# A change to a kernel

A Trainium2 kernel in raw Bass. Each change is traced through the code before it is run; then its result is given, and at the end why.

## The inputs

From the reference program:

~~~python
D_MODEL = 1024
BATCH = 1
SEQ = 512
DEPTH = 1
DEC_BATCH = 8
DEC_SEQ = 1
PAST_LEN = 4096
PAGE_SIZE = 128
D_MIX = D_MODEL
C_CONV = D_MIX // 2
C_SSM = D_MIX - C_CONV
CONV_WIDTH = 31
SSM_GROUP = 16
SSM_GROUPS = C_SSM // SSM_GROUP
SSM_STATE = 64
PEER_HEADS = 8
N_KEYS = 128
N_EXPERTS = N_KEYS * N_KEYS
PEER_TOPK = 16
D_KEY = 128
PEER_BLOCK = 128
EPS = 1e-6
DT_MIN = 1e-3
DT_MAX = 1e-1
kernel_name = "hybrid_conv_s5_peer_adaln_step"
~~~

The reference program's inputs, by name, type and shape:

~~~text
x_prompt: float32 [1, 512, 1024]
x_sample: float32 [8, 1, 1024]
state_conv: float32 [1, 8, 30, 512]
state_ssm_re: float32 [1, 8, 32, 64]
state_ssm_im: float32 [1, 8, 32, 64]
c_prompt: float32 [1, 1024]
c_sample: float32 [8, 1024]
norm1_g: float32 [1, 1024]
norm2_g: float32 [1, 1024]
w_ada: float32 [1, 1024, 6144]
b_ada: float32 [1, 6144]
w_in: float32 [1, 1024, 1536]
conv_w: float32 [1, 31, 512]
conv_b: float32 [1, 512]
conv_ln_g: float32 [1, 512]
conv_ln_b: float32 [1, 512]
ssm_lambda_re: float32 [1, 32, 64]
ssm_lambda_im: float32 [1, 32, 64]
ssm_log_dt: float32 [1, 32]
ssm_b_re: float32 [1, 32, 64, 16]
ssm_b_im: float32 [1, 32, 64, 16]
ssm_c_re: float32 [1, 32, 16, 64]
ssm_c_im: float32 [1, 32, 16, 64]
ssm_d: float32 [1, 512]
ssm_w_glu: float32 [1, 512, 512]
w_out: float32 [1, 1024, 1024]
peer_w_q: float32 [1, 1024, 1024]
peer_keys: float32 [1, 8, 2, 128, 64]
peer_u: float32 [1, 16384, 1024]
peer_v: float32 [1, 16384, 1024]
final_norm_g: float32 [1024]
w_ada_final: float32 [1024, 2048]
b_ada_final: float32 [2048]
~~~

## The kernel

This version passes the check below. Parts that the changes do not touch are left out, as marked.

~~~python
from contextlib import ExitStack
import concourse.bass as bass
from concourse import mybir
F32 = mybir.dt.float32
F32R = mybir.dt.float32r
U32 = mybir.dt.uint32
I32 = mybir.dt.int32
ALU = mybir.AluOpType
ACT = mybir.ActivationFunctionType
AX = mybir.AxisListType
P = 128
D = 1024
KD = D // P
TP, TS = 512, 8
T = TP + TS
L = 8
NC = TP // L
HALVES = ((0, TP // 2), (TP // 2, T))
CC = 512
CT = CC // P
CW = 31
SG, SQ, SN = 32, 16, 64
ST = SG * SN // P
HEADS, NK, TOPK, DK = 8, 128, 16, 64
# ... lines 25 to 27 left out
TILES = ((0, 128), (128, 256), (256, 384), (384, 452), (452, 520))
NTT = len(TILES)
EPS = 1e-6
NRAW = 4
RAW = 1024
JB = 8
NB = NK // JB
# ... lines 35 to 38 left out
NG = T - ND
NGT = 4
NGG = NG // NGT
NGA = GT // NGT
# ... lines 43 to 45 left out
GATE0 = 38
GATE1 = GATE0 + 74
GCH = 119
# ... lines 49 to 54 stand in the diff
SH1, SC1, G1, SH2, SC2, G2, SHF, SCF = (8 * i for i in range(8))
INV2PI = 0.15915494309189535
TWO_PI_HI = 6.28125
# ... lines 58 to 63 left out
NEG = -3.0e38
PAIR = 16
def ada(pair, first, last):
# ... lines 67 to 82 stand in the diff
NSP = len(SPLIT)
FSP = {_kind: [STREAM[_n][0] for _n in SPLIT].index(_kind) for _kind in ("in", "out", "q")}
assert NSP % 2 == 0
assert NPRE % NRAW == 0
FIRST = {}
for _n, (_kind, _f) in enumerate(STREAM):
    FIRST.setdefault(_kind, _n)
def after(eng, sem, value):
    if isinstance(value, int) and value <= 0:
        return
    eng.wait_ge(sem, value)
def build(nc, dr, out):
    with ExitStack() as base:
        def sb(stack, name, shape, dt=F32):
            return stack.enter_context(nc.sbuf_tensor(name, shape, dt))
        def sem(name):
            return base.enter_context(nc.semaphore(name))
        hd = nc.dram_tensor("act_spill", [NK, P, T], F32, kind="Internal").ap()
        gpd = nc.dram_tensor("gate_spill", [NB, P, NGS, JB * GBLK], F32, kind="Internal").ap()
        vrd = nc.dram_tensor("v_rows", [P * NK, D], F32, kind="Internal").ap()
        ud = nc.dram_tensor("u_shuffle", [SG, SQ, L, NC], F32, kind="Internal").ap()
# ... lines 104 to 107 left out
        bada = sb(base, "bada_sb", [P, NMOD])
        ngain = sb(base, "ngain_sb", [P, 3, KD])
# ... lines 110 to 112 left out
        rstd = sb(base, "rstd", [P, T])
# ... lines 114 to 118 left out
        ps = base.enter_context(nc.psum_tensor("ps", [P, 8, 512], F32))
        with ExitStack() as s5:
            with ExitStack() as lo_:
                h1lo = sb(lo_, "h1_lo", [P, KD, T], F32R)
                mixlo = sb(lo_, "mixin_lo", [P, KD, T], F32R)
            h1 = sb(s5, "h1", [P, KD, T])
            mixin = sb(s5, "mixin", [P, KD, T])
            uT = sb(s5, "uT", [P, CT, T])
            FO = sb(s5, "FO", [P, 2, ST, L, SQ])
            with ExitStack() as sp_:
                hlm = sb(sp_, "hlm", [P, 2, 2, RAW], F32R)
                rhi = sb(sp_, "rows_hi", [P, KD, T], F32R)
            ET = sb(s5, "ET", [P, 2, ST, P])
            Tm = sb(s5, "Tm", [P, SG, P])
            sb(s5, "rows_hi_end", [P, 64])
            cv = sb(s5, "conv_out", [P, CT, T])
            U = sb(s5, "U", [P, SG, NC + 2 * TS])
            S = sb(s5, "S", [P, 2, ST, NC + TS])
            ssp = sb(s5, "ssp", [P, 2, ST])
            hc = sb(s5, "hc", [P, CT, CW - 1 + TP])
            stc = sb(s5, "stc_sb", [P, CT, TS, CW])
            cw = sb(s5, "cw_sb", [P, CT, CW])
            cvec = sb(s5, "cvec_sb", [P, 4, CT])
            cT = sb(s5, "cT_sb", [P, KD, 1 + TS])
            par = sb(s5, "par_sb", [P, 3, ST])
            bm = sb(s5, "bm_sb", [P, 2, ST, SQ])
            cm = sb(s5, "cm_sb", [P, 2, ST, SQ])
            h0 = sb(s5, "h0_sb", [P, 2, ST, TS])
# ... lines 147 to 170 left out
        with ExitStack() as tk:
            hl = sb(tk, "hl", [P, 2, 2, RAW], F32R)
# ... lines 173 to 179 left out
            with ExitStack() as tp:
# ... lines 181 to 205 left out
                sc = sb(tp, "sc", [P, NTT, 2 * HEADS, NK])
# ... lines 207 to 219 left out
        s_small = sem("small_inputs_loaded")
# ... lines 221 to 230 left out
        s_rstd = sem("rstd_ready")
# ... lines 232 to 237 left out
        s_win = sem("input_projection_ready")
# ... lines 239 to 265 left out
        s_cn = sem("conv_normed")
        s_hcm = sem("conv_rows_ready")
        s_h1s = sem("h1_samples_split_hi")
        s_h1l = sem("h1_split_lo")
        s_rh = sem("rows_split_hi")
        s_rl = sem("rows_split_lo")
        s_mix = sem("mix_product_ready")
        s_x1 = sem("residual_updated")
        s_xs = sem("samples_gated_product")
        s_keys = sem("keys_loaded")
# ... lines 276 to 281 stand in the diff
        s_exi = sem("softmax_exponents_in")
        s_exo = sem("softmax_exponents_out")
# ... lines 284 to 287 left out
        s_hi = sem("weight_tile_hi")
        s_lo = sem("weight_tile_lo")
# ... lines 290 to 298 left out
        s_w = sem("weighted_activation")
        s_wh = sem("weighted_activation_hi")
        s_wl = sem("weighted_activation_lo")
# ... lines 302 to 308 stand in the diff
        s_io = sem("iota_in_psum")
        s_go = sem("gathered_rows_copied")
# ... lines 311 to 316 left out
        for kind, _ in STREAM:
# ... lines 318 to 320 left out
            else:
                USED.append(({"ada": s_mod, "glu": s_glu}[kind], counted[kind]))
# ... lines 323 to 347 left out
        def size(t):
            return TILES[t][1] - TILES[t][0]
# ... lines 350 to 352 left out
        def natural(rows):
            return rows.rearrange("p (c i) -> p i c", i=L)
        SQ_BEFORE = {"rms1": 0, "conv": KD, "rms2": KD + CT, "final": 2 * KD + CT}
        SQU_BEFORE = {"rms1": 0, "conv": KD - 1, "rms2": KD + CT - 2, "final": 2 * KD + CT - 3}
        STAT = {"rms1": 1, "mean": 2, "conv": 3, "rms2": 4, "final": 5}
        RSTD = {"rms1": 1, "conv": 2, "rms2": 3, "final": 4}
        APPLY = {"rms1": 0, "rms2": 1, "final": 2}
        @block.sync
        def _(sp):
            def load(n):
                kind, f = STREAM[n]
                if n >= NRAW:
                    sp.wait_ge(*USED[n - NRAW])
                w = 512 if kind == "glu" else RAW
                sp.dma_start(raw[:, n % NRAW, 0:w], dr["w_" + kind][f]).then_inc(s_raw[n % NRAW], 16)
# ... lines 368 to 373 stand in the diff
                load(n)
                if n == FIRST["q"] + 1:
                    sp.wait_ge(s_Y, CT)
                    sp.dma_start(keys[:], dr["keys"]).then_inc(s_keys, 16)
            for m in range(NRAW):
                sp.wait_ge(*USED[NPRE - NRAW + m])
                sp.dma_start(raw[:, m, :], dr["u"][m]).then_inc(s_raw[m], 16)
            def peer_tile(n):
                sp.dma_start(raw[:, n % NRAW, :], dr["u"][n] if n < NK else dr["v"][n - NK])\
                    .then_inc(s_raw[n % NRAW], 16)
            def v_rows(n):
                b, q = divmod(n, KD)
                dst = vrd.rearrange("(i n) d -> i n d", n=NK)[:, b * JB:(b + 1) * JB, q * P:(q + 1) * P]
                sp.dma_start(dst, dr["v"][n].rearrange("p (j d) -> p j d", d=P)).then_inc(s_vrow, 16)
            def load_gates(b):
                sp.dma_start(GBP[b % 2][:, :, :, :].rearrange("p k j t -> p (k j t)"),
                             gpd[b].rearrange("p k n -> p (k n)")).then_inc(s_gl[b % 2], 16)
            def load_act(j):
                sp.dma_start(hring[:, j % 4, :], hd[j][:, 0:ND]).then_inc(s_hl[j % 4], 16)
            stored = 0
            for m in range(NK):
                sp.wait_ge(s_wlo, 2 * (m + 1))
                peer_tile(m + NRAW)
                sp.wait_ge(s_act, NTT + m + 1)
                sp.dma_start(hd[m], actr[:, m % HR, :]).then_inc(s_hst[m % HR], 16)
                for n in range(9 * m // 8, min(9 * (m + 1) // 8, NK)):
                    v_rows(n)
                while GBLK * (stored + 1) <= tokens_before(m):
                    sp.wait_ge(s_gev, SELC + GPB * (stored + 1))
# ... lines 403 to 406 left out
                if m == PRE:
                    for i in range(HR):
                        sp.wait_ge(s_hst[i], 16 * (m // HR))
                    for i in range(2):
                        sp.wait_ge(s_gst[i], 16 * ((NGS + 1 - i) // 2))
                    for j in range(4):
                        load_act(j)
                if m == PRE + 1:
                    load_gates(0)
                if m == PRE + 2:
                    load_gates(1)
                for j in H_AT.get(m - PRE, ()):
                    sp.wait_ge(s_w, j - 3)
                    load_act(j)
            for i in range(HR):
                sp.wait_ge(s_hst[i], 16 * NK // HR)
            for mm in range(NK):
                n = NK + mm
                if n + NRAW < 2 * NK:
                    lows_ready(sp, n, 2)
                    peer_tile(n + NRAW)
                if mm + 12 < NK:
# ... lines 429 to 437 stand in the diff
                sp.dma_start(out["y"][:, k], yo[:, k, :]).then_inc(s_out, 16)
            sp.wait_ge(s_out, 16 * KD)
        @block.gpsimd
        def _(pool):
# ... lines 442 to 449 left out
            pool.memset(XR[:, :, L:2 * L - 1, :], 0.0)
            pool.memset(XI[:, :, L:2 * L - 1, :], 0.0)
            pool.memset(Cbd[:], 0.0)
            pool.memset(U[:, :, NC:NC + 2 * TS], 0.0)
# ... lines 454 to 458 left out
            def split_lo(k, ring):
                pool.wait_ge(s_hi, k + 1)
                pool.tensor_tensor(ring[:, k % 2, 1, :], raw[:, SPLIT[k] % NRAW, :], ring[:, k % 2, 0, :].bitcast(F32),
                                   ALU.subtract).then_inc(s_lo, 1)
            def load_chunk_rows(i):
# ... lines 464 to 467 left out
                else:
                    dst, src = U[P - SQ:P, :, NC + TS:NC + 2 * TS], usd
                pool.dma_start(dst, src.rearrange("g q c -> q g c")).then_inc(s_ul, 16)
            for t in range(CT):
                pool.wait_ge(s_uev, t + 1)
                pool.dma_start(ud.rearrange("(t g) q i c -> t (g q) (i c)", t=CT)[t], uT[:, t, 0:TP]).then_inc(s_ush, 16)
                pool.dma_start(usd.rearrange("(t g) q s -> t (g q) s", t=CT)[t], uT[:, t, TP:T]).then_inc(s_ush, 16)
            pool.wait_ge(s_ush, 16 * 2 * CT)
            pool.wait_ge(s_const, 1)
            for i in range(L + 2):
                load_chunk_rows(i)
            pool.wait_ge(s_hc, CT)
            pool.dma_start(out["conv_p"], hc[:, :, TP:TP + CW - 1]).then_inc(s_os, 16)
            for c in range(CT):
                pool.dma_start(out["conv_s"][:, c], stc[:, c, :, 1:CW]).then_inc(s_os, 16)
# ... lines 483 to 485 left out
            for k in range(2, KD):
                split_lo(FSP["out"] + k, hlm)
            def low_half(n, half):
                c = slice(512 * half, 512 * half + 512)
                pool.wait_ge(s_whi, 2 * n + half + 1)
# ... lines 491 to 502 stand in the diff
                    after(pool, s_vd, g - VG + 1)
                pool.indirect_dma_start(vring[:, g % VG, c, :], None, vrd,
                                        bass.IndirectOffsetOnAxis(ap=idv[:, tok:tok + 1], axis=0))\
                    .then_inc(s_gv[g % VG], 16)
            for k in range(FSP["q"], NSP):
                split_lo(k, hl)
# ... lines 509 to 515 left out
            for i in range(HR):
                pool.wait_ge(s_hst[i], 16 * NK // HR)
            gather_acts(0)
# ... lines 519 to 535 stand in the diff
            act.wait_ge(s_trig_in, 1)
            act.activation(K[:, 12:14, :], K[:, 10:12, :], ACT.Sin).then_inc(s_trig, 1)
            def modulation_rows(pair):
                act.wait_ge(s_mod, PAIR * (pair + 1))
                after(act, s_adt, pair)
                act.activation(adaR[:], ps[:, 6, :], ACT.Copy).then_inc(s_ade, 1)
            def split_hi(k, ring):
                n_ = SPLIT[k] if k < NSP else NPRE + k - NSP
                act.wait_ge(s_raw[n_ % NRAW], 16 * (n_ // NRAW + 1))
                act.activation(ring[:, k % 2, 0, :], raw[:, n_ % NRAW, :], ACT.Copy).then_inc(s_hi, 1)
# ... lines 546 to 550 left out
            def root(norm):
                act.wait_ge(s_rec, RSTD[norm])
                act.activation(rstd[:], rstd[:], ACT.Sqrt).then_inc(s_rstd, 1)
            def shifts(norm, dst, first):
                for k in range(KD):
                    act.wait_ge(s_hs, APPLY[norm] * (KD + 1) + k + 2)
                    act.activation(dst[:, k, 0:TP], dst[:, k, 0:TP], ACT.Identity,
                                   bias=mods[:, first + k, 0:1]).then_inc(s_h, 1)
# ... lines 559 to 561 left out
            modulation_rows(0)
            act.wait_ge(s_hs, 1)
            act.activation(rhi[:, :, TP:T], h1[:, :, TP:T], ACT.Copy).then_inc(s_h1s, 1)
            for k in range(KD):
                act.wait_ge(s_hs, k + 2)
                act.activation(rhi[:, k, 0:TP], h1[:, k, 0:TP], ACT.Identity,
                               bias=mods[:, SH1 + k, 0:1]).then_inc(s_h, 1)
                if k in (2, 5):
                    split_hi(FSP["in"] + k // 3, hlm)
            for t in range(CT):
                act.wait_ge(s_win, t + 1)
                split_hi(FSP["in"] + t + 2, hlm)
                for h, (a, b) in enumerate(HALVES):
                    last = act.activation(uT[:, t, a:b], ps[:, in_bank(t) + h, 0:b - a], ACT.Copy)
                last.then_inc(s_uev, 1)
            for t in range(CT):
                for w in (CT + 2 * t, CT + 2 * t + 1):
                    act.wait_ge(s_win, w + 1)
                    if w + 2 < 3 * CT:
                        split_hi(FSP["in"] + w + 2, hlm)
                after(act, s_hc, t)
# ... lines 583 to 590 stand in the diff
                if e < 4:
                    dst, src = Kt[:, e, :], src[:, 0:MQ]
                elif e < 12:
                    dst = ET[:, (e - 4) // 4, 4 * (e % 4):4 * (e % 4) + 4, :].rearrange("p t n -> p (t n)")
                else:
                    n4, ih = divmod(e - 12, 2)
                    dst = Tm[:, 8 * n4:8 * n4 + 8, 64 * ih:64 * ih + 64].rearrange("p g (i q) -> p i g q", q=SQ)
                    src = src.rearrange("p (i g q) -> p i g q", i=4, g=8)
                act.activation(dst, src, ACT.Copy).then_inc(s_prepe, 1)
            act.wait_ge(s_V, 1)
            for a in range(2):
                for b in range(3):
# ... lines 603 to 608 stand in the diff
                act.activation(Ysb[:, b].rearrange("p i (g h q) -> p g h i q", h=2, q=SQ)[:, :, g2],
                               ps[0:NC + TS, 4 * g2 + b, :].rearrange("p (g i q) -> p g i q", g=4, i=L),
                               ACT.Copy).then_inc(s_Ye, 1)
            def gelu_y(t):
                act.wait_ge(s_yt, t + 1)
                for h in range(2):
                    act.activation(yT[:, t, h * 256:(h + 1) * 256].rearrange("p (i c) -> p i c", i=4),
                                   ps[:, 4 * h + t, 0:4 * (NC + TS)].rearrange("p (i c) -> p i c", i=4)[:, :, 0:NC],
                                   ACT.Gelu_apprx_tanh)
                act.activation(yT[:, t, TP:T], ps[:, t, NC:NC + TS], ACT.Gelu_apprx_tanh).then_inc(s_z, 1)
# ... lines 619 to 623 left out
            gelu_y(CT - 1)
            for t in range(CT):
                act.wait_ge(s_glu, t + 1)
# ... lines 627 to 647 stand in the diff
                    split_hi(FSP["out"] + k + 2, hlm)
                act.wait_ge(s_x1, k + 1)
# ... lines 650 to 659 stand in the diff
            for k in range(KD):
                act.wait_ge(s_hs, KD + 1 + k + 2)
                act.activation(h2[:, 0, k, 0:TP], h2f[:, k, 0:TP], ACT.Identity,
                               bias=mods[:, SH2 + k, 0:1]).then_inc(s_h, 1)
            def peer_hi(n, half):
# ... lines 665 to 669 left out
                act.activation(hl[:, n % 2, 0, c], raw[:, n % NRAW, c], ACT.Copy).then_inc(s_whi, 1)
            modulation_rows(3)
            for k in range(KD):
                act.wait_ge(s_q, k + 1)
                if k + 2 < KD:
                    split_hi(FSP["q"] + k + 2, hl)
                else:
                    peer_hi(k + 2 - KD, 0)
                    peer_hi(k + 2 - KD, 1)
                for h, (a, b) in enumerate(HALVES):
                    last = act.activation(qT[:, k, a:b], ps[:, 2 * (k % 2) + h, 0:b - a], ACT.Copy)
# ... lines 681 to 687 stand in the diff
                last.then_inc(s_act, 1)
            def final_squares(q):
                act.wait_ge(s_x1, NK + q + 1)
# ... lines 691 to 693 left out
            def activation(m):
                act.wait_ge(s_ph, 2 * (m + 1))
                after(act, s_hst[m % HR], 16 * (m // HR))
                for h, (a, b) in enumerate(HALVES):
                    last = act.activation(actr[:, m % HR, a:b], ps[:, 2 * (m % 2) + h, 0:b - a], ACT.Gelu_apprx_tanh)
                last.then_inc(s_act, 1)
            def exponents(first, last, done):
                act.wait_ge(s_exi, done)
                n = size(first)
                act.activation(selv[0:n, first:last, 2, :], expo[0:n, first:last, :], ACT.Exp).then_inc(s_exo, 1)
            def gate_copy(g):
                step, i = divmod(g, GPB)
# ... lines 706 to 708 left out
                act.activation(stage[:, step % 2, :, 4 * i:4 * i + 4].rearrange("p j t -> p t j"),
                               ps[:, 4 + g % 2, :].rearrange("p (t j) -> p t j", t=4), ACT.Copy).then_inc(s_gev, 1)
            def weighted_hi(j):
                act.wait_ge(s_w, j + 1)
                if j % JB == 0 and j >= JB:
                    act.wait_ge(s_ph, 2 * (NK + JB * (j // JB - 1)))
                act.activation(WHL[j // JB % 2][:, 0, j % JB, :], wf[:, j % 2, :], ACT.Copy).then_inc(s_wh, 1)
            copied = 0
            for m in range(NK):
# ... lines 718 to 728 left out
                if m == GATE0 - 1:
                    act.wait_ge(s_selp, 1)
                    for kind in range(3):
                        act.activation(selT[:, kind, 0:ND], ps[:, 4 + kind, 0:ND], ACT.Copy).then_inc(s_gev, 1)
                if m == GCH - 3:
                    exponents(TPD, NTT, 2)
                if m == GCH - 1:
                    act.wait_ge(s_selp, 2)
                    act.activation(selT[:, :, ND:T], ps[:, 4:7, 0:NG], ACT.Copy).then_inc(s_gev, 1)
                for j in W_AT.get(m - PRE, ()):
                    weighted_hi(j)
            for mm in range(NK):
# ... lines 741 to 745 left out
                if mm in SET_END:
# ... lines 747 to 749 left out
                    act.activation(gout[:], ps[:, b:b + 2, :].rearrange("p a n -> p (a n)"), ACT.Copy).then_inc(s_go, 1)
# ... lines 751 to 756 left out
        def _(dve):
# ... lines 758 to 786 left out
            dve.wait_ge(s_small, 16 * NSMALL)
# ... lines 788 to 842 left out
            def split_lo(k):
                dve.wait_ge(s_hi, k + 1)
                dve.tensor_tensor(hlm[:, k % 2, 1, :], raw[:, SPLIT[k] % NRAW, :], hlm[:, k % 2, 0, :].bitcast(F32),
                                  ALU.subtract).then_inc(s_lo, 1)
# ... lines 847 to 851 left out
            def modulations(pair):
                dve.wait_ge(s_adt, pair + 1)
                cols = ps[:, 7, :].rearrange("p (j g s) -> p g j s", j=4, g=4)[:, :, :, 0:1 + TS]
                f0 = PAIR * pair
                dve.tensor_tensor(mods[:, f0:f0 + PAIR, :].rearrange("p (g j) s -> p g j s", g=4), cols,
                                  bada[:, f0:f0 + PAIR].rearrange("p (g j o) -> p g j o", g=4, o=1).broadcast_to(
                                      [P, 4, 4, 1 + TS]), ALU.add).then_inc(s_mods, 1)
                dve.wait_ge(s_mods, pair + 1)
# ... lines 860 to 862 left out
            def reciprocals(norm, width):
                dve.wait_ge(s_stat, STAT[norm])
                for h, (a, b) in enumerate(HALVES):
                    last = dve.tensor_scalar(rstd[:, a:b], ps[:, 4 + h, 0:b - a], 1.0 / width, EPS, ALU.mult, ALU.add)
                link(last)
                dve.reciprocal(rstd[:], rstd[:]).then_inc(s_rec, 1)
            def variance(norm, width):
                reciprocals(norm, width)
                dve.wait_ge(s_rstd, RSTD[norm])
# ... lines 872 to 882 left out
            for g2 in range(2):
                rows = slice(64 * g2, 64 * g2 + 64)
                dve.tensor_copy(Cbd[rows, 0, :, g2, :], cm[rows, 0])
                dve.tensor_scalar(Cbd[rows, 1, :, g2, :], cm[rows, 1], -1.0, None, ALU.mult).then_inc(s_Xr, 1)
# ... lines 887 to 891 left out
            dve.wait_ge(s_rstd, RSTD["rms1"])
# ... lines 893 to 899 left out
            for q in range(KD):
                dve.wait_ge(s_h, q + 1)
                dve.scalar_tensor_tensor(h1lo[:, q, 0:TP], h1[:, q, 0:TP], mods[:, SH1 + q, 0:1],
                                         rhi[:, q, 0:TP].bitcast(F32), ALU.add, ALU.subtract).then_inc(s_h1l, 1)
# ... lines 904 to 907 left out
            dve.tensor_tensor(XI[:, :, 0:L, :], XI[:, :, 0:L, :], xt, ALU.add).then_inc(s_Xr, 1)
# ... lines 909 to 916 left out
            def conv_rows(t):
                dve.wait_ge(s_win, CT + 2 * t + 2)
# ... lines 919 to 928 left out
            def conv_taps(count, tiles):
                for _ in range(count):
                    t = min(tiles, key=lambda u: taps[u])
                    w = taps[t]
                    if w == CW:
                        return
                    if w == 0:
                        dve.wait_ge(s_hc, t + 1)
                        ins = dve.tensor_scalar(cv[:, t, 0:TP], hc[:, t, 0:TP], cw[:, t, 0:1], cvec[:, 0, t:t + 1],
                                                ALU.mult, ALU.add)
                    else:
                        dve.wait_ge(s_cv, tapped_at[t])
                        ins = dve.scalar_tensor_tensor(cv[:, t, 0:TP], hc[:, t, w:w + TP], cw[:, t, w:w + 1], cv[:, t, 0:TP],
                                                       ALU.mult, ALU.add)
                    ins.then_inc(s_cv, 1)
                    taps[t] += 1
                    tapped_at[t] = sum(taps)
            conv_rows(0)
            conv_taps(4, (0,))
            split_lo(FSP["in"] + 8)
            conv_taps(6, (0,))
            split_lo(FSP["in"] + 9)
            conv_rows(1)
            conv_taps(4, (0, 1))
            split_lo(FSP["in"] + 10)
            conv_taps(6, (0, 1))
            split_lo(FSP["in"] + 11)
# ... lines 956 to 962 stand in the diff
            dve.wait_ge(s_prepe, 4)
# ... lines 964 to 969 stand in the diff
            dve.wait_ge(s_hc, CT)
            for t in range(CT):
                last = dve.tensor_tensor(prod[:, t], stc[:, t],
                                         cw[:, t, :].rearrange("p (o w) -> p o w", o=1).broadcast_to([P, TS, CW]), ALU.mult)
            link(last)
            link(dve.tensor_reduce(cv[:, :, TP:T], prod, AX.X, ALU.add))
            link(dve.tensor_tensor(cv[:, :, TP:T], cv[:, :, TP:T],
                                   cvec[:, 0, :].rearrange("p (t o) -> p t o", o=1).broadcast_to([P, CT, TS]), ALU.add))
            dve.memset(R[:, 0, :, 0:1], 1.0)
            link(dve.memset(R[:, 1, :, 0:1], 0.0))
            for i in range(6):
# ... lines 981 to 986 stand in the diff
            tt(wt[:], vi, R[:, 1], ALU.mult)
            tt(W2[:, 0], W2[:, 0], wt[:], ALU.add)
# ... lines 989 to 991 left out
            link(dve.tensor_copy(wt[:], per_state(MAG8, NC)))
            link(dve.memset(wt[:, :, 0:1], 0.0))
# ... lines 994 to 999 stand in the diff
            tt(ssp[:, 0, :], V[:, 0, :, NC - 1], wt[:, :, NC - 1], ALU.subtract)
            dve.tensor_tensor(V[:, 1, :, 0:NC], W2[:, 0], R[:, 1], ALU.mult)
            tt(wt[:], W2[:, 1], R[:, 0], ALU.mult)
            tt(S[:, 1, :, 1:NC], V[:, 1, :, 0:NC - 1], wt[:, :, 0:NC - 1], ALU.add)
            dve.tensor_tensor(ssp[:, 1, :], V[:, 1, :, NC - 1], wt[:, :, NC - 1], ALU.add)
            dve.tensor_copy(S[:, :, :, NC:NC + TS], h0[:]).then_inc(s_S, 1)
            conv_taps(CT * CW, tuple(range(CT)))
# ... lines 1007 to 1030 stand in the diff
            def residual(f, first_gate, done):
                q, gate, bank = x[:, f, :], mods[:, first_gate + f, :], 2 * (f % 2)
                dve.tensor_tensor(smalls[:, f, :], ps[:, bank + 1, 256:256 + TS], gate[:, 1:1 + TS],
# ... lines 1034 to 1038 left out
                dve.tensor_tensor(q[:, TP:T], q[:, TP:T], smalls[:, f, :], ALU.add).then_inc(s_x1, 1)
# ... lines 1040 to 1042 left out
            modulations(2)
            gain(1, SC2)
            variance("rms2", D)
# ... lines 1046 to 1048 left out
            dve.tensor_tensor(h2[:, 1, :, TP:T], h2f[:, :, TP:T], h2[:, 0, :, TP:T].bitcast(F32), ALU.subtract)\
                .then_inc(s_h2l, 1)
            for q in range(KD):
                dve.wait_ge(s_h, KD + q + 1)
                dve.scalar_tensor_tensor(h2[:, 1, q, 0:TP], h2f[:, q, 0:TP], mods[:, SH2 + q, 0:1],
                                         h2[:, 0, q, 0:TP].bitcast(F32), ALU.add, ALU.subtract).then_inc(s_h2l, 1)
# ... lines 1055 to 1065 stand in the diff
                c = slice(NGT * g, NGT * (g + 1))
                dve.tensor_tensor(Wd[:, g % 2, :, g % NGA], ga[:, c], selT[:, 2, ND + NGT * g:ND + NGT * (g + 1)],
                                  ALU.mult).then_inc(s_wd, 1)
            def select(t, passed):
                nt = size(t)
# ... lines 1071 to 1077 left out
                for h in range(HEADS):
                    for s in range(2):
                        top16(v16[A, h, s, :], i16[A, h, s, :], sc[A, t, 2 * h + s, :], NK)
# ... lines 1081 to 1164 left out
            def weigh(j):
# ... lines 1166 to 1170 left out
                dve.tensor_tensor(wf[:, j % 2, :].rearrange("p (k t) -> p k t", t=GBLK),
                                  hring[:, j % 4, :].rearrange("p (k t) -> p k t", t=GBLK),
                                  GBP[b % 2][:, :, jj, :], ALU.mult).then_inc(s_w, 1)
# ... lines 1174 to 1229 left out
        def _(pe):
            def tile(n_):
                pe.wait_ge(s_raw[n_ % NRAW], 16 * (n_ // NRAW + 1))
            def modulation_rows(pair, first, last_):
                for q in range(first, last_):
                    if q == 0:
                        after(pe, s_mods, pair)
                    for c in range(2):
                        n_ = STREAM.index(("ada", PAIR * pair + KD * c + q))
                        tile(n_)
                        for h in range(2):
                            g = 32 * (2 * c + h)
                            last = pe.matmul(ps[g:g + 32, 6, :], sil[:, q, :], raw[:, n_ % NRAW, h * 512:(h + 1) * 512],
                                             start=q == 0, stop=q == KD - 1)
                        last.then_inc(s_mod, 1)
            def modulation_columns(pair):
                pe.wait_ge(s_ade, pair + 1)
                for j in range(4):
                    last = pe.transpose(ps[:, 7, j * P:(j + 1) * P], adaR[:, j * P:(j + 1) * P], ident[:])
                last.then_inc(s_adt, 1)
# ... lines 1250 to 1255 left out
            def split_dense(kind, ring, rows, taken, sem_, then=lambda t: None):
                for t in range(3 * CT if kind == "in" else KD):
                    k = FSP[kind] + t
                    pe.wait_ge(s_lo, k + 1)
                    if kind == "in":
                        if 3 <= t < 7:
                            pe.wait_ge(s_uev, t - 2)
                        elif t >= 7:
                            pe.wait_ge(s_hc, (t - 5) // 2)
                    elif t >= 2:
                        pe.wait_ge(taken, t - 1)
                    if kind == "out" and t >= 3:
                        sum_squares("rms2", t - 3)
                    bank = in_bank(t) if kind == "in" else 2 * (t % 2)
                    for i, q in enumerate(K_ORDER[kind]):
                        if kind == "out" and t == 0 and (i == 0 or i >= CT):
                            pe.wait_ge(s_rl, max(1, i - CT + 2))
                        if kind != "out" and t == 0:
                            pe.wait_ge(s_h1l if kind == "in" else s_h2l, i + 2)
                        for w, r in PASSES:
                            for h, (a, b) in enumerate(HALVES):
                                last = pe.matmul(ps[:, bank + h, 0:b - a], ring[:, k % 2, w, q * P:(q + 1) * P],
                                                 rows[r][:, q, a:b], start=i == 0 and (w, r) == (0, 0),
                                                 stop=i == KD - 1 and (w, r) == (1, 0))
                    last.then_inc(sem_, 1)
                    then(t)
# ... lines 1282 to 1294 left out
            pe.wait_ge(s_sil, 1)
            modulation_rows(0, 0, KD // 2)
            pe.wait_ge(s_const, 1)
# ... lines 1298 to 1309 stand in the diff
            for e in range(20):
                if e >= 2:
# ... lines 1312 to 1319 left out
                elif e < 12:
                    for j in range(4):
                        last = pe.transpose(ps[:, bank, j * P:(j + 1) * P],
                                            X[(e - 4) // 4][:, 4 * (e % 4) + j, 0:L, :].rearrange("p m q -> p (m q)"), ident[:])
                else:
                    n4, ih = divmod(e - 12, 2)
                    pe.wait_ge(s_dg, n4 + 1)
                    for j in range(4):
# ... lines 1328 to 1333 stand in the diff
            for t in range(ST):
                for g in range(2):
                    for a in range(2):
                        c = (t % 6) * (NC + 2 * TS)
# ... lines 1338 to 1350 stand in the diff
                pe.wait_ge(s_Ye, 2 * t + 2)
                for i in range(L):
                    n = NC + TS if i == 0 else NC
                    c = (i % 4) * (NC + TS)
                    last = pe.transpose(ps[:, 4 * (i // 4) + t, c:c + n], Ysb[0:n, t, i, :], ident[0:n, 0:n])
                last.then_inc(s_yt, 1)
            for t in range(ST):
                for a in range(2):
                    for g in range(2):
                        rows = slice(64 * g, 64 * g + 64)
                        last = pe.matmul(chunk_out(t, g), S[rows, a, t], FO[rows, a, t].rearrange("p i q -> p (i q)"),
# ... lines 1362 to 1368 left out
            for w in range(CT):
# ... lines 1370 to 1373 left out
                for q in range(CT):
                    if w == 0 and q >= 2:
                        pe.wait_ge(s_z, q + 1)
                    for h, (a, b) in enumerate(HALVES):
# ... lines 1378 to 1392 stand in the diff
                sum_squares("rms2", q)
            modulation_rows(3, 0, KD)
            split_dense("q", hl, (h2[:, 0], h2[:, 1]), s_qe, s_q)
            modulation_columns(3)
            pe.wait_ge(s_keys, 16)
            pe.wait_ge(s_qe, KD)
            pe.wait_ge(s_mods, 4)
# ... lines 1400 to 1405 stand in the diff
                        rows = slice(DK * part, DK * part + DK)
                        last = pe.matmul(ps[0:b - a, 4 * (1 - t % 2) + 2 * part + h // 4, (h % 4) * NK:(h % 4 + 1) * NK],
                                         qT[rows, h, a:b], keys[rows, h, :], start=True, stop=True)
                last.then_inc(s_sc, 1)
            def chosen_d():
                pe.wait_ge(s_top, 1)
                pe.wait_ge(s_act, NTT)
# ... lines 1413 to 1417 left out
            def chosen_g():
                pe.wait_ge(s_top, 2)
                pe.wait_ge(s_gev, SELC + GPB * NGS)
                for kind in range(3):
                    for t in range(TPD, NTT):
# ... lines 1423 to 1426 left out
            def row_sums(g):
                pe.wait_ge(s_wd, g + 1)
                s, j = divmod(g, NGA)
                pe.wait_ge(s_gv[g % VG], 16 * NGT * (g // VG + 1))
                for half in range(2):
                    for c in range(NGT):
                        last = pe.matmul(ps[32 * c:32 * c + 32, acc_bank(s) + half, :], Wd[:, g % 2, c, :],
                                         vring[:, g % VG, c, 512 * half:512 * half + 512], start=j == 0, stop=j == NGA - 1)
                last.then_inc(s_vd, 1)
            def token(tok):
                g, i = divmod(tok, 4)
# ... lines 1438 to 1442 left out
            def first_product(m):
                pe.wait_ge(s_act, NTT + m - 1)
                for q in range(KD):
                    if q % 4 == 0:
                        pe.wait_ge(s_wlo, 2 * m + q // 4 + 1)
                    for w, r in PASSES:
                        for h, (a, b) in enumerate(HALVES):
                            last = pe.matmul(ps[:, 2 * (m % 2) + h, 0:b - a], hl[:, m % 2, w, q * P:(q + 1) * P],
                                             h2[:, r, q, a:b], start=q == 0 and (w, r) == (0, 0),
                                             stop=q == KD - 1 and (w, r) == (1, 0))
                    if q % 4 == 3:
# ... lines 1454 to 1459 stand in the diff
                    chosen_d()
                if m == GCH - 1:
                    chosen_g()
            pe.wait_ge(s_act, NTT + NK)
            for mm in range(NK):
                b, q = divmod(mm, KD)
                if q == 0:
                    pe.wait_ge(s_wl, JB * (b + 1))
                after(pe, s_x1, KD + mm - 1 if mm >= 2 else 0)
                if b == NB - 1 and q >= 3:
                    sum_squares("final", q - 3)
                for j in range(KD):
                    if j % 4 == 0:
                        lows_ready(pe, NK + mm, j // 4 + 1)
                    for w, r in PASSES:
                        last = pe.matmul(ps[:, mm % 2, 0:ND], hl[:, mm % 2, w, j * P:(j + 1) * P], WHL[b % 2][:, r, j, :],
# ... lines 1476 to 1527 left out
def kernel(**inputs):
# ... lines 1529 to 1534 left out
    dr = {n: nc.dram_tensor(f"in_{n}", a.shape, F32, kind="ExternalInput").ap() for n, a in arrays.items()}
# ... lines 1536 to 1546 left out
~~~

## The check

Each version is built for the chip and then run in the instruction-level simulator with its race detector on. The run must end, and the outputs must be finite and agree with the reference within bounds. A version can fail by a data race, a semaphore race, a deadlock, NaN or inf, wrong values, a read of memory that it has not written, or a refusal by the build. The simulator fills memory that was never written with NaN and refuses most reads of bytes that still belong to an earlier tile. The race detector takes semaphore waits and drains, with what follows from them, as order. Queue order serves between TensorE's matmuls and transposes, except in the row-tile case below; on another engine it does not order a compute instruction's write after an earlier compute instruction's read, whatever the distance. It also counts as data races, when nothing orders them, two engines on one PSUM bank and 32-partition quadrant, reads included; two matmuls from different row tiles of one tiling mode into one bank and quadrant; and two Pool instructions in which different Q7 cores both read or both write the same 16 partitions, the cores being counted from each operand's start partition. A wait on an engine's compute instruction covers its earlier compute instructions. Most reads of SBUF or PSUM bytes last written under another tensor's name are refused, padding included.

## Change 1, to the kernel above

~~~diff
--- before.py
+++ after.py
@@ -49,6 +49,7 @@
 PRE = 120
 VR0 = 4
 VG = 2
+GA = 4
 HR = 2
 NSMALL = 12
 NMOD = 64
@@ -67,16 +68,12 @@
     return [("ada", PAIR * pair + KD * c + q) for q in range(first, last) for c in range(2)]
 def tiles_of(kind, *indices):
     return [(kind, f) for f in indices]
-STREAM = (ada(0, 0, KD) + tiles_of("in", 8, 9)
-          + ada(1, 0, 2) + tiles_of("in", 10, 11)
-          + ada(1, 2, 4) + tiles_of("in", 0, 4)
-          + ada(1, 4, 6) + tiles_of("in", 1, 5)
-          + ada(1, 6, 8) + tiles_of("in", 2, 6, 3, 7)
+STREAM = (ada(0, 0, KD) + tiles_of("in", 8, 9, 10, 11, 0, 4, 1, 5, 2, 6, 3, 7)
+          + ada(1, 0, KD)
           + tiles_of("glu", 0, 1, 2, 3)
-          + tiles_of("out", 0, 1) + ada(2, 0, 5)
-          + tiles_of("out", 2, 3) + ada(2, 5, 8)
-          + tiles_of("out", 4, 5, 6, 7)
-          + tiles_of("q", 0, 1) + ada(3, 0, 8)
+          + ada(2, 0, 6) + tiles_of("out", 0, 1)
+          + ada(2, 6, KD) + tiles_of("out", 2, 3, 4, 5, 6, 7)
+          + tiles_of("q", 0, 1) + ada(3, 0, KD)
           + tiles_of("q", 2, 3, 4, 5, 6, 7))
 NPRE = len(STREAM)
 SPLIT = [_n for _n, (_kind, _) in enumerate(STREAM) if _kind in ("in", "out", "q")]
@@ -276,6 +273,7 @@
         s_q = sem("query_product_ready")
         s_qe = sem("queries_copied")
         s_sc = sem("scores_ready")
+        s_scd = sem("scores_half_copied")
         s_h2s = sem("h2_split_hi")
         s_h2l = sem("h2_split_lo")
         s_top = sem("selection_ready")
@@ -302,7 +300,7 @@
         s_vlo = sem("v_half_tile_lo")
         s_vrow = sem("v_rows_laid_out")
         s_idx = sem("row_indices_ready")
-        s_ga = [sem(f"activations_gathered_{i}") for i in range(VG)]
+        s_ga = [sem(f"activations_gathered_{i}") for i in range(GA)]
         s_gv = [sem(f"v_rows_gathered_{i}") for i in range(VG)]
         s_wd = sem("row_weights_ready")
         s_vd = sem("v_rows_summed")
@@ -368,6 +366,11 @@
             sp.dma_start(cT[:], dr["cT"]).then_inc(s_c, 16)
             for n in range(NRAW):
                 load(n)
+            for name, t in (("par", par[:]), ("bm", bm[:]), ("cm", cm[:]), ("h0", h0[:]),
+                            ("cw", cw[:]), ("cvec", cvec[:]), ("bada", bada[:]), ("ngain", ngain[:])):
+                sp.dma_start(t, dr[name]).then_inc(s_small, 16)
+            for c in range(CT):
+                sp.dma_start(stc[:, c, :, 0:CW - 1], dr["stc"][:, c]).then_inc(s_small, 16)
             for k in range(KD):
                 sp.dma_start(x[:, k, :], dr["x"][:, k]).then_inc(s_xl, 16)
             for n in range(NRAW, NPRE):
@@ -429,9 +432,12 @@
                     sp.wait_ge(s_w, mm + JB + 1)
                     load_act(mm + 12)
                 b = mm // JB
-                if mm % JB == JB - 1 and b + 2 < NB:
+                if mm == 0:
+                    sp.wait_ge(s_w, JB)
+                    load_gates(2)
+                if mm % JB == JB - 1 and b + 3 < NB:
                     sp.wait_ge(s_w, JB * (b + 2))
-                    load_gates(b + 2)
+                    load_gates(b + 3)
             sp.wait_ge(s_hs, 3 * (KD + 1))
             for k in range(KD):
                 sp.wait_ge(s_h, 2 * KD + k + 1)
@@ -491,12 +497,12 @@
                 pool.tensor_tensor(hl[:, n % 2, 1, c], raw[:, n % NRAW, c], hl[:, n % 2, 0, c].bitcast(F32),
                                    ALU.subtract).then_inc(s_wlo, 1)
             def gather_acts(g):
-                after(pool, s_wd, g - VG + 1)
+                after(pool, s_wd, g - GA + 1)
                 for c in range(NGT):
                     tok = g * NGT + c
                     pool.indirect_dma_start(ga[:, tok:tok + 1], None, hd.rearrange("n p (t o) -> (n p t) o", o=1),
                                             bass.IndirectOffsetOnAxis(ap=ida[:, tok:tok + 1], axis=0))\
-                        .then_inc(s_ga[g % VG], 16)
+                        .then_inc(s_ga[g % GA], 16)
             def gather_v(g, c):
                 tok = g * NGT + c
                 if c == 0:
@@ -519,17 +525,14 @@
             pool.wait_ge(s_vrow, 16 * NK)
             for c in range(NGT):
                 gather_v(0, c)
+            gather_acts(1)
             for g in range(1, NGG):
-                gather_acts(g)
+                if g + 1 < NGG:
+                    gather_acts(g + 1)
                 for c in range(NGT):
                     gather_v(g, c)
         @block.scalar
         def _(act):
-            for name, t in (("par", par[:]), ("bm", bm[:]), ("cm", cm[:]), ("h0", h0[:]),
-                            ("cw", cw[:]), ("cvec", cvec[:]), ("bada", bada[:]), ("ngain", ngain[:])):
-                act.dma_start(t, dr[name]).then_inc(s_small, 16)
-            for c in range(CT):
-                act.dma_start(stc[:, c, :, 0:CW - 1], dr["stc"][:, c]).then_inc(s_small, 16)
             act.wait_ge(s_c, 16)
             act.wait_ge(s_silz, 1)
             act.activation(sil[:, :, 0:1 + TS], cT[:], ACT.Silu).then_inc(s_sil, 1)
@@ -583,8 +586,6 @@
                 for h, (a, b) in enumerate(HALVES):
                     last = act.activation(sq[:, 0, a:b], ps[:, in_bank(CT + 2 * t + 1) + h, 0:b - a], ACT.Sigmoid)
                 last.then_inc(s_sig, 1)
-                if t == 2:
-                    modulation_rows(1)
             for e in range(20):
                 act.wait_ge(s_prep, e + 1)
                 src = ps[:, 4 + e % 2, :]
@@ -603,6 +604,7 @@
                     t0, t1 = 6 * b, min(6 * b + 6, ST)
                     act.activation(V[:, a, t0:t1, :].rearrange("p t c -> p (t c)"),
                                    ps[:, 3 * a + b, 0:(t1 - t0) * (NC + 2 * TS)], ACT.Copy).then_inc(s_Ve, 1)
+            modulation_rows(1)
             def chunk_outputs(e):
                 b, g2 = divmod(e, 2)
                 act.wait_ge(s_Y, b + 1)
@@ -627,21 +629,17 @@
                 for h, (a, b) in enumerate(HALVES):
                     last = act.activation(uT[:, t, a:b], ps[:, 2 * (t % 2) + h, 0:b - a], ACT.Sigmoid)
                 last.then_inc(s_gsig, 1)
-            split_hi(FSP["out"], hlm)
-            split_hi(FSP["out"] + 1, hlm)
             act.wait_ge(s_hsm, CT)
             act.activation(rhi[:, CT:KD, :], mixin[:, CT:KD, :], ACT.Copy).then_inc(s_rh, 1)
             act.wait_ge(s_cvd, 1)
             squares("conv", cv, CT)
+            split_hi(FSP["out"], hlm)
+            split_hi(FSP["out"] + 1, hlm)
             root("conv")
             for t in range(CT):
                 act.wait_ge(s_cn, t + 1)
-                act.activation(mixin[:, t, 0:TP].rearrange("p (i c) -> p i c", i=L), natural(cv[:, t, 0:TP]), ACT.Silu,
-                               scale=cvec[:, 1, t:t + 1], bias=cvec[:, 2, t:t + 1])
-                act.activation(mixin[:, t, TP:T], cv[:, t, TP:T], ACT.Silu,
+                act.activation(mixin[:, t, :], mixin[:, t, :], ACT.Silu,
                                scale=cvec[:, 1, t:t + 1], bias=cvec[:, 2, t:t + 1]).then_inc(s_hcm, 1)
-                act.wait_ge(s_hcm, t + 1)
-                act.activation(rhi[:, t, :], mixin[:, t, :], ACT.Copy).then_inc(s_rh, 1)
             for k in range(KD):
                 if k + 2 < KD:
                     act.wait_ge(s_mix, k + 1)
@@ -650,10 +648,10 @@
                 if k >= 2:
                     act.wait_ge(s_squ, SQU_BEFORE["rms2"] + k - 1)
                 act.activation(sq[:, k % 2, :], x[:, k, :], ACT.Square).then_inc(s_sq, 1)
-                if k == 5:
+                if k == 3:
                     modulation_rows(2)
-            split_hi(FSP["q"], hl)
-            split_hi(FSP["q"] + 1, hl)
+                if k in (4, 5):
+                    split_hi(FSP["q"] + k - 4, hl)
             root("rms2")
             act.wait_ge(s_hs, KD + 1 + 1)
             act.activation(h2[:, 0, :, TP:T], h2f[:, :, TP:T], ACT.Copy).then_inc(s_h2s, 1)
@@ -681,7 +679,7 @@
                 last.then_inc(s_qe, 1)
             for t in range(NTT):
                 act.wait_ge(s_sc, t + 1)
-                for q in range(4):
+                for q in range(2):
                     part, h4 = divmod(q, 2)
                     last = act.activation(sc[0:size(t), t, 8 * h4 + part:8 * h4 + 8:2, :],
                                           ps[0:size(t), 4 * (1 - t % 2) + q, :].rearrange("p (a n) -> p a n", n=NK), ACT.Copy)
@@ -956,7 +954,6 @@
             conv_rows(2)
             conv_taps(12, (0, 1))
             conv_rows(3)
-            modulations(1)
             for i in range(5):
                 q = (k(20 + 2 * i), k(21 + 2 * i))
                 cmul([k(22 + 2 * i), k(23 + 2 * i)], q, q, k(18))
@@ -964,6 +961,7 @@
             for n4 in range(CT):
                 lag0 = Kt[:, n4, (L - 1) * SQ:L * SQ]
                 dve.scalar_tensor_tensor(lag0, mask, cvec[:, 3, n4:n4 + 1], lag0, ALU.mult, ALU.add).then_inc(s_dg, 1)
+            conv_taps(6, tuple(range(CT)))
             prod = wt[:, :, :].rearrange("p t c -> p (t c)")[:, 0:CT * TS * CW].rearrange(
                 "p (t s w) -> p t s w", t=CT, s=TS)
             dve.wait_ge(s_prep, 12)
@@ -981,6 +979,7 @@
                 m = 1 << i
                 q = [per_state(k(20 + 2 * i + a), m) for a in (0, 1)]
                 cmul([R[:, a, :, m:2 * m] for a in (0, 1)], q, [R[:, a, :, 0:m] for a in (0, 1)], wt[:, :, 0:m])
+            conv_taps(4, tuple(range(CT)))
             dve.wait_ge(s_Ve, 6)
             vr, vi = V[:, 0, :, 0:NC], V[:, 1, :, 0:NC]
             dve.tensor_tensor(W2[:, 0], vr, R[:, 0], ALU.mult)
@@ -994,6 +993,7 @@
             wtf = wt[:, :, :].rearrange("p t c -> p (t c)")
             for a in range(2):
                 link(dve.tensor_tensor_scan(W2f[:, a, :], wtf, W2f[:, a, :], 0.0, ALU.mult, ALU.add))
+            modulations(1)
             dve.tensor_tensor(V[:, 0, :, 0:NC], W2[:, 0], R[:, 0], ALU.mult)
             tt(wt[:], W2[:, 1], R[:, 1], ALU.mult)
             dve.tensor_tensor(S[:, 0, :, 1:NC], V[:, 0, :, 0:NC - 1], wt[:, :, 0:NC - 1], ALU.subtract)
@@ -1007,24 +1007,29 @@
             for t in range(CT):
                 dve.wait_ge(s_gsig, t + 1)
                 dve.tensor_tensor(mixin[:, CT + t, :], yT[:, t, :], uT[:, t, :], ALU.mult).then_inc(s_hsm, 1)
-            split_lo(FSP["out"])
             dve.wait_ge(s_stat, STAT["mean"])
             for h, (a, b) in enumerate(HALVES):
                 mean = ps[:, 4 + h, 0:b - a].rearrange("p (o n) -> p o n", o=1).broadcast_to([P, CT, b - a])
                 last = dve.scalar_tensor_tensor(cv[:, :, a:b], mean, -1.0 / CC, cv[:, :, a:b], ALU.mult, ALU.add)
             last.then_inc(s_cvd, 1)
-            split_lo(FSP["out"] + 1)
             def rows_lo(c, done):
                 dve.wait_ge(s_rh, done)
                 dve.tensor_tensor(mixlo[:, c, :], mixin[:, c, :], rhi[:, c, :].bitcast(F32),
                                   ALU.subtract).then_inc(s_rl, 1)
             rows_lo(slice(CT, KD), 1)
             dve.wait_ge(s_cvd, 1)
-            variance("conv", CC)
+            reciprocals("conv", CC)
+            split_lo(FSP["out"])
+            dve.wait_ge(s_rstd, RSTD["conv"])
             for t in range(CT):
-                dve.tensor_tensor(cv[:, t, :], cv[:, t, :], rstd[:], ALU.mult).then_inc(s_cn, 1)
+                dve.tensor_tensor(mixin[:, t, 0:TP].rearrange("p (i c) -> p i c", i=L), natural(cv[:, t, 0:TP]),
+                                  natural(rstd[:, 0:TP]), ALU.mult)
+                dve.tensor_tensor(mixin[:, t, TP:T], cv[:, t, TP:T], rstd[:, TP:T], ALU.mult).then_inc(s_cn, 1)
             for t in range(CT):
+                dve.wait_ge(s_hcm, t + 1)
+                dve.tensor_copy(rhi[:, t, :], mixin[:, t, :]).then_inc(s_rh, 1)
                 rows_lo(t, t + 2)
+            split_lo(FSP["out"] + 1)
             a1 = [PW[:, a, :, 1:2].broadcast_to([P, ST, TS]) for a in (0, 1)]
             cmul([ssn[:, 0], ssn[:, 1]], a1, [h0[:, 0], h0[:, 1]], wt[:, :, 0:TS])
             dve.tensor_tensor(ssn[:], ssn[:], V[:, :, :, NC + TS:NC + 2 * TS], ALU.add).then_inc(s_S, 1)
@@ -1055,11 +1060,21 @@
             modulations(3)
             gain(2, SCF)
             dve.wait_ge(s_h2l, KD + 1)
+            def scores_half(t):
+                dve.wait_ge(s_sc, t + 1)
+                for q in range(2, 4):
+                    part, h4 = divmod(q, 2)
+                    last = dve.tensor_copy(sc[0:size(t), t, 8 * h4 + part:8 * h4 + 8:2, :],
+                                           ps[0:size(t), 4 * (1 - t % 2) + q, :].rearrange("p (a n) -> p a n", n=NK))
+                last.then_inc(s_scd, 1)
+            for t in range(NTT):
+                scores_half(t)
             dve.wait_ge(s_act, NTT)
+            dve.wait_ge(s_scd, NTT)
             dve.memset(Wd[:], 0.0)
             dve.tensor_copy(ps[:, 7, 0:P], iota[:]).then_inc(s_io, 1)
             def row_weights(g):
-                dve.wait_ge(s_ga[g % VG], 16 * NGT * (g // VG + 1))
+                dve.wait_ge(s_ga[g % GA], 16 * NGT * (g // GA + 1))
                 if g >= 2:
                     dve.wait_ge(s_vd, g - 1)
                     dve.memset(Wd[:, g % 2, :, (g - 2) % NGA], 0.0)
@@ -1298,12 +1313,8 @@
             column_sums(sq_rows, KD, SQ_BEFORE["rms1"], True)
             modulation_rows(0, KD // 2, KD)
             modulation_columns(0)
-            def second_modulations(t):
-                if t % 2 and t < 8:
-                    modulation_rows(1, t - 1, t + 1)
-                if t == 9:
-                    modulation_columns(1)
-            split_dense("in", hlm, (rhi, h1lo), None, s_win, second_modulations)
+            split_dense("in", hlm, (rhi, h1lo), None, s_win)
+            modulation_rows(1, 0, 2)
             pe.wait_ge(s_Xr, 3)
             pe.wait_ge(s_hc, CT - 1)
             X = (XR, XI)
@@ -1328,6 +1339,8 @@
                         m = L - 1 - (4 * ih + j)
                         last = pe.transpose(ps[:, bank, j * P:(j + 1) * P], Kt[:, n4, m * SQ:m * SQ + P], ident[:])
                 last.then_inc(s_prep, 1)
+                if e == 15:
+                    modulation_rows(1, 2, 4)
             pe.wait_ge(s_prepe, 20)
             pe.wait_ge(s_hc, CT)
             pe.wait_ge(s_ul, 16 * (L + 2))
@@ -1338,13 +1351,19 @@
                         last = pe.matmul(ps[64 * g:64 * g + 64, 3 * a + t // 6, c:c + NC + 2 * TS],
                                          ET[:, a, t, 64 * g:64 * g + 64], U[:, 2 * t + g, :], start=True, stop=True)
             last.then_inc(s_V, 1)
+            modulation_rows(1, 4, 6)
             def chunk_out(t, g):
                 return ps[0:NC + TS, 4 * g + t // 4, (t % 4) * P:(t % 4 + 1) * P]
+            def direct_chunks(g, first, last_):
+                for t in range(first, last_):
+                    pe.matmul(chunk_out(t, g), U[:, 2 * t + g, 0:NC + TS], Tm[:, 2 * t + g, :], start=t % 4 == 0, stop=False)
             pe.wait_ge(s_Ve, 6)
+            direct_chunks(0, 0, ST)
+            modulation_rows(1, 6, KD)
+            direct_chunks(1, 0, ST // 2)
+            modulation_columns(1)
             pe.wait_ge(s_mods, 2)
-            for g in range(2):
-                for t in range(ST):
-                    pe.matmul(chunk_out(t, g), U[:, 2 * t + g, 0:NC + TS], Tm[:, 2 * t + g, :], start=t % 4 == 0, stop=False)
+            direct_chunks(1, ST // 2, ST)
             pe.wait_ge(s_S, 1)
             pe.wait_ge(s_Fr, 1)
             def y_rows(t):
@@ -1378,15 +1397,15 @@
                         last = pe.matmul(ps[:, 2 * (w % 2) + h, 0:b - a], raw[:, n_ % NRAW, q * P:(q + 1) * P], yT[:, q, a:b],
                                          start=q == 0, stop=q == CT - 1)
                 last.then_inc(s_glu, 1)
-            modulation_rows(2, 0, 1)
+            modulation_rows(2, 0, 2)
             pe.wait_ge(s_cv, CT * CW)
             column_sums(lambda q: cv[:, q, :], CT, None, False)
             column_sums(sq_rows, CT, SQ_BEFORE["conv"], True)
-            modulation_rows(2, 1, 5)
+            modulation_rows(2, 2, 6)
             def third_modulations(t):
-                if t == 3:
-                    modulation_rows(2, 5, KD)
-                if t == 6:
+                if t == 0:
+                    modulation_rows(2, 6, KD)
+                if t == 4:
                     modulation_columns(2)
             split_dense("out", hlm, (rhi, mixlo), s_x1, s_mix, third_modulations)
             for q in range(KD - 3, KD):
@@ -1400,6 +1419,7 @@
             for t in range(NTT):
                 if t >= 2:
                     pe.wait_ge(s_act, t - 1)
+                    pe.wait_ge(s_scd, t - 1)
                 a, b = TILES[t]
                 for h in range(HEADS):
                     for part in range(2):
@@ -1454,6 +1474,7 @@
                         last.then_inc(s_ph, 1)
                     if slot_token(m, q) is not None:
                         token(slot_token(m, q))
+            pe.wait_ge(s_scd, NTT)
             for m in range(NK):
                 first_product(m)
                 if m == GATE0 - 1:
~~~

### Trace

1. Hunks in order.
- `GA = 4`: ring count for `s_ga`.
- `STREAM`: new order of tiles through `raw` (4 slots); shifts `SPLIT`, `USED`.
- New semaphore `s_scd`; `s_ga` has GA entries.
- Sync queue: 12 small loads move here from scalar.
- Sync tail: `load_gates(2)` at mm 0, then `b + 3`, on `GBP`, `s_gl`.
- Pool: `gather_acts` uses GA and runs one group ahead.
- Scalar: `modulation_rows(1)` after the V copies; `split_hi` of out 0, 1 after the squares; Silu in place on `mixin`; `modulation_rows(2)` at k 3; `split_hi` of q 0, 1 at k 4, 5; half of the score copies.
- Vector: `modulations(1)` after the scans; extra `conv_taps`; `mixin` product and `rhi` copy; `split_lo` of out 0, 1 moved; `scores_half`.
- Tensor: pair 1 and 2 modulation rows moved (bank 6), columns (bank 7), `direct_chunks` (banks 0-7), `s_scd` waits.

2. Stream numbers. ada0 is 0-15, in 16-27, ada1 28-43, glu 44-47, ada2 q 0-5 is 48-59, out 0,1 are 60,61, ada2 q 6,7 is 62-65, out 2-7 are 66-71, q 0,1 are 72,73, ada3 74-89, q 2-7 are 90-95. The total is 96, divisible by 4. In `SPLIT`, in is k 0-11, out 12-19, q 20-27, so `FSP["out"]` = 12 and `FSP["q"]` = 20. TensorE takes ada1 as rows (0,2), (2,4), (4,6), (6,8), then glu, then ada2 (0,2), (2,6), then out 0, then (6,8). That matches the stream.

3. Small loads. 8 + 4 = 12 increments of 16 meet `dve.wait_ge(s_small, 16 * NSMALL)`. They wait on nothing new: only the first NRAW loads, which need no `USED`, stand in front of them. Closed.

4. Banks for pair 1. Do the chunk products hit banks 6 and 7 while the modulations live there? V uses banks 3a + t//6, at most 5. `direct_chunks(0, 0, ST)` uses banks 0-3, after `s_Ve` 6. Rows (6,8) finish bank 6. `direct_chunks(1, 0, 8)` uses 4 and 5. `modulation_columns(1)` needs `s_ade` 2, which ACT gives after its V copies. `pe.wait_ge(s_mods, 2)` then stands before `direct_chunks(1, 8, 16)` in banks 6 and 7. DVE reaches `modulations(1)` without needing `s_Y`. That wait closes both banks, and no cycle appears.

5. Conv tail. DVE writes `mixin[:, t]` from `cv` and `rstd`, with both sides in the same `p i c` order; the `s_cn` increment on the second product covers the first. ACT waits `s_cn` t+1, DVE waits `s_hcm` t+1, copies to `rhi` with `s_rh` going to t+2, and `rows_lo(t, t + 2)` waits that before it overwrites the `mixin` bytes as `mixlo`. The later rewrite of `rstd` is ordered after its reads through `s_cn` and `s_hcm`. Closed as far as printed; the earlier users of those `mixin` bytes may stand in left-out lines.

6. `s_lo` now: DVE does k 12 before the `mixin` products and k 13 after `rows_lo(3)`; Pool does k 14 on. Can Pool's increment arrive before DVE's k 13? TensorE t=0 needs `s_rl` 5, which no longer covers k 13. ACT's `split_hi(14)` needs tile 66. The sync queue issues 66 only after load 65, which waits `USED[61]`. The lines that fill `USED` for split tiles are left out; tile 61 is last read by `split_lo(13)`, so a sound entry there is that increment of `s_lo`. On that basis Pool is ordered after DVE. Not a finding on the printed lines.

7. ACT's residual loop. The lines are `if k + 2 < KD:`, `act.wait_ge(s_mix, k + 1)`, `split_hi(FSP["out"] + k + 2, hlm)`, then `act.wait_ge(s_x1, k + 1)`, the square, and the new `if k in (4, 5): split_hi(FSP["q"] + k - 4, hl)`. By hand:
- k=0: `split_hi(14)`, `s_hi` becomes 15.
- k=3: `split_hi(17)`, `s_hi` 18, then `modulation_rows(2)`.
- k=4: `split_hi(18)`, `s_hi` 19; then `split_hi(20, hl)`, `s_hi` 20.
- k=5: `split_hi(19)`, `s_hi` 21; then `split_hi(21, hl)`, `s_hi` 22.
- k=6, 7: no split.
Each consumer of k waits `s_hi` >= k+1, so the counts assume issue in order of k. Is that order broken? Yes: 18, 20, 19, 21. The old code split q only after the whole loop.

8. Can ACT's `split_hi(20)` finish at all at k=4? It waits tile 72 in slot 0. Load 72 needs tile 68 (k 16) released by Pool, and Pool does `split_lo(16)` once `s_hi` is 17, which has passed. The sync queue's loads 66-71 need only tiles 62-67 used. `modulation_rows(2)` at k=3 needs `s_mod` 48, which TensorE gives after out t=0, and `modulation_columns(2)` at t=4 needs `s_ade` 3 from that activation. No deadlock.

9. Pool's side: `for k in range(2, KD): split_lo(FSP["out"] + k, hlm)`. For k 19 it runs `pool.wait_ge(s_hi, 20)`, met by `split_hi(20)`. It then reads `raw[:, 71 % 4]`, reads `hlm[:, 1, 0]` and writes `hlm[:, 1, 1]`. ACT's `split_hi(19)`, which writes `hlm[:, 1, 0]`, comes later in ACT's queue and is waited for by nothing on Pool before that read. So that write and Pool's read of the same bytes are unordered. The slot still holds k 17's high part when Pool may read.

10. Does another wait rescue it? ACT's `split_hi(19)` waits `s_mix` 6 and tile 71, not Pool. TensorE t=5 reads `hlm[:, 1]` for k 17, with `s_mix` 6 following; of `s_mix` Pool at k 19 knows only 5, through ACT's k=4 wait, and ACT's `s_squ` wait there reaches no further than the `sum_squares` ahead of t=5's products. So Pool's write to `hlm[:, 1, 1]` is also unordered with TensorE's read of k 17's low part. Tile 71's DMA adds `s_raw[3]`, which Pool itself never waits on.

11. Is this a semaphore race instead? All `s_hi` increments come from ACT, in queue order, so wait value 20 always meets the same increment, only the wrong one. The class is a data race; wrong values would follow.

12. Remaining places. `GBP`: at mm 0 the wait `s_w` 8 frees slot 0 for gates 2; at mm 7 the wait 16 frees slot 1 for gates 3; the last load is 15. Gathers: `s_ga[g % 4]` rises 64 per use, and the reader's `g // GA + 1` agrees. Scores: ACT reads banks base+0, 1 and DVE base+2, 3, so the banks differ. TensorE waits both `s_act` t-1 and `s_scd` t-1 for reuse, and `s_scd` NTT before the first product; DVE waits both before selecting. All closed.

13. Weighing. The swapped `split_hi` order holds on every schedule, since it is ACT's program order against Pool's count. It is met in the output projection, ahead of the score and gather changes. The expected report is a data race on `hlm` slot 1 between Pool's `split_lo(19)` and ACT's `split_hi(19)` or TensorE's read at t=5.

Verdict before the run: it fails with a data race (chance of passing: 4 in 100).

### Result

The version failed with a data race.

~~~text
RaceCondition: Single-core race (core 0)
WRITE(hlm) without proper synchronization with prior op READ(hlm) which is PE instruction #1312, but this WRITE is only synchronized with PE instructions through #1282.
Prior Instruction I-12096 :  PE Matmult out=[dt.float32@ps_set+1536:[[4096, 128], [1, 264]]] in=[dt.float32r@rows_hi_set+256:[[4160, 128], [1, 264]], dt.float32r@hlm_set+3072:[[4096, 128], [1, 128]]] start_tensor_calc=False stop_tensor_calc=False tile_size=(128, 128) tile_position=(0, 0) 
Current Instruction I-1572 :  PL TensorTensor wait:S[weight_tile_hi]>=20 out=[dt.float32r@hlm_set+3072:[[4096, 128], [1, 1024]]] in=[dt.float32@raw_set+3072:[[4096, 128], [1, 1024]], dt.float32@hlm_set+2048:[[4096, 128], [1, 1024]]] op=AluOpType.subtract  update:S[weight_tile_lo]++1
~~~

## Trying a fix

Steps 7, 9 and 10 found this. The waiting Pool instruction is `split_lo(19)` with `s_hi` >= 20; the write and the earlier PE read meet at `hlm_set+3072`, the low half of slot 1, PE #1312 against #1282. A repair is to issue out's k 19 before q's k 20, keeping the early q splits.

~~~diff
--- before.py
+++ after.py
@@ -651,6 +651,6 @@
                 if k == 3:
                     modulation_rows(2)
-                if k in (4, 5):
-                    split_hi(FSP["q"] + k - 4, hl)
+                if k in (5, 6):
+                    split_hi(FSP["q"] + k - 5, hl)
             root("rms2")
             act.wait_ge(s_hs, KD + 1 + 1)
~~~

ACT now issues 18 at k=4, 19 then 20 at k=5, and 21 at k=6, so `s_hi` 20 means `split_hi(19)`, which itself waits `s_mix` 6. Tiles 72 and 73 need only tiles 68 and 69 released, so no deadlock appears. The remaining risks are an early `hl` write over bytes whose earlier users stand in left-out lines, and a fault in the later hunks that the race hid; both look smaller than the cure. Chance of passing: 77 in 100.

The patched version passed the check.

The code now gives the order 18, 19, 20, 21; with it the reported race is gone and the check finds no second fault. The patched version was not run on a chip. The patch cures the fault and gives up one loop step of early issue for each q split. "need only tiles 68 and 69 released" leaves out that the sync queue also issues loads 72 and 73 behind the earlier loads and their waits. That release rests on left-out `USED` lines, as the `hl` risk does on others.

## Why change 1 failed

The rule comes from the code: `pool.wait_ge(s_hi, k + 1)` names split k only if ACT issues the splits in order of k. The earlier kernel kept that order by splitting q after the loop.

A chip could be harmed (not run): the Trainium skill's architecture page says engines synchronize only through semaphores. Pool could subtract k = 17's high part and overwrite a low part still being read.

The trace in hindsight. The verdict was right. Step 7 decided it with the order 18, 20, 19, 21, and step 10 found the pair that the message reports; step 9 had named the ACT write to `hlm[:, 1, 0]` as a further unordered access that the message does not name. The result settles which report came, a choice step 13 left open: TensorE's read. Step 3 was wrong that only the first NRAW loads stand in front of the small loads: the `cT` load stands there too, without a wait in the printed lines, and the verdict does not turn on it. Step 6 rested on left-out `USED` lines, step 8 assumed Pool's release of tile 68 from the same lines, and step 5 left earlier users of the `mixin` bytes open. The failing run got past these points before its report, which names none of them. The patched version leaves the lines of steps 5 and 6 as they were, so its pass supports both. It supports step 8 only in the new order, since the query split at k=4 is gone.

To carry over. When a change moves splits between places in one engine's program and consumers wait on a shared running count such as `k + 1`, write out the issue order and check that each count that a consumer waits for is still reached only at or after the increment of the split it needs.
